# A change to a kernel

A Trainium2 kernel in raw Bass. Each change is traced through the code before it is run; then its result is given, and at the end why.

## The inputs

From the reference program:

~~~python
D_MODEL = 1024
BATCH = 1
SEQ = 512
DEPTH = 1
DEC_BATCH = 8
DEC_SEQ = 8
PAST_LEN = 4096
PAGE_SIZE = 128
HEAD_DIM = 64
N_HEADS_DIFF = 4
DIFF_V_DIM = 2 * HEAD_DIM
N_HEADS_DIL = 8
DIL_PAIRS = ((128, 1), (512, 4), (2048, 16))
WINDOW_MAX = 2048
Q_BLOCK = 128
D_FF = -(-8 * D_MODEL // (3 * 256)) * 256
ROPE_THETA = 10000.0
NORM_EPS = 1e-6
SUBLN_EPS = 1e-5
Q_A_COLS = N_HEADS_DIFF * 2 * HEAD_DIM
V_A_COLS = N_HEADS_DIFF * DIFF_V_DIM
QKV_B_COLS = N_HEADS_DIL * HEAD_DIM
QKV_COLS = 2 * Q_A_COLS + V_A_COLS + 3 * QKV_B_COLS
MIX_WIDTH = V_A_COLS + QKV_B_COLS
SPLIT_POINTS = (Q_A_COLS, 2 * Q_A_COLS, 2 * Q_A_COLS + V_A_COLS,
                2 * Q_A_COLS + V_A_COLS + QKV_B_COLS, 2 * Q_A_COLS + V_A_COLS + 2 * QKV_B_COLS)
SCALE = HEAD_DIM ** -0.5
kernel_name = "hymba_diff_dilated_decode_step"
_drawn_inputs = setup_inputs
def setup_inputs(seed: int = 0) -> dict:
    key = jax.random.key(seed)
    ks = jax.random.split(key, 24)
    f32 = jnp.float32
    n_pages = PAST_LEN // PAGE_SIZE
    n_pool = (5 * DEC_BATCH * n_pages + 3) // 4
    w_buf = min(WINDOW_MAX, PAST_LEN)
    def nrm(k, shape, scale=1.0):
        return scale * jax.random.normal(k, shape, f32)
    page_table = jax.random.permutation(ks[4], n_pool)[:DEC_BATCH * n_pages].reshape(DEC_BATCH, n_pages).astype(jnp.int32)
    return {
        "x_prompt": nrm(ks[0], (BATCH, SEQ, D_MODEL)),
        "x_sample": nrm(ks[1], (DEC_BATCH, DEC_SEQ, D_MODEL)),
        "cache_k_diff": nrm(ks[2], (DEPTH, n_pool, PAGE_SIZE, N_HEADS_DIFF, 2 * HEAD_DIM)),
        "cache_v_diff": nrm(ks[3], (DEPTH, n_pool, PAGE_SIZE, N_HEADS_DIFF, DIFF_V_DIM)),
        "page_table": page_table,
        "state_k_win": nrm(ks[5], (DEPTH, DEC_BATCH, w_buf, N_HEADS_DIL, HEAD_DIM)),
        "state_v_win": nrm(ks[6], (DEPTH, DEC_BATCH, w_buf, N_HEADS_DIL, HEAD_DIM)),
        "norm_attn_g": 1.0 + nrm(ks[7], (DEPTH, D_MODEL), 0.01),
        "w_in": nrm(ks[8], (DEPTH, D_MODEL, QKV_COLS), D_MODEL ** -0.5),
        "lambda_q1": nrm(ks[9], (DEPTH, HEAD_DIM), 0.1),
        "lambda_k1": nrm(ks[10], (DEPTH, HEAD_DIM), 0.1),
        "lambda_q2": nrm(ks[11], (DEPTH, HEAD_DIM), 0.1),
        "lambda_k2": nrm(ks[12], (DEPTH, HEAD_DIM), 0.1),
        "subln_g": 1.0 + nrm(ks[13], (DEPTH, DIFF_V_DIM), 0.01),
        "w_out": nrm(ks[14], (DEPTH, MIX_WIDTH, D_MODEL), MIX_WIDTH ** -0.5),
        "norm_ffn_g": 1.0 + nrm(ks[15], (DEPTH, D_MODEL), 0.01),
        "w_gate": nrm(ks[16], (DEPTH, D_MODEL, D_FF), D_MODEL ** -0.5),
        "w_up": nrm(ks[17], (DEPTH, D_MODEL, D_FF), D_MODEL ** -0.5),
        "w_down": nrm(ks[18], (DEPTH, D_FF, D_MODEL), D_FF ** -0.5),
        "norm_final_g": 1.0 + nrm(ks[19], (D_MODEL,), 0.01),
    }
def setup_inputs(seed=0):
    import zlib
    import numpy as np
    out = dict(_drawn_inputs(seed))
    spreads = {}
    factors = {'norm_attn_g': 5.638,
     'lambda_q1': 6.487,
     'lambda_k1': 8.0,
     'subln_g': 38.311,
     'norm_ffn_g': 32.178,
     'norm_final_g': 31.997,
     'lambda_q2': 8.0,
     'lambda_k2': 8.0}
    for name, (base, spread) in spreads.items():
        noise = np.random.default_rng([zlib.crc32(name.encode()), seed]).standard_normal(out[name].shape)
        drawn = base * np.exp(spread * noise) if base else spread * noise
        out[name] = __import__('jax').numpy.asarray(drawn.astype(out[name].dtype))
    for name, factor in factors.items():
        out[name] = (out[name] * factor).astype(out[name].dtype)
    return out
~~~

## The kernel

This version passes the check below. Parts that the changes do not touch are left out, as marked.

~~~python
import math
import numpy as np
import concourse.bass as bass
from concourse import mybir
F32 = mybir.dt.float32
F32R = mybir.dt.float32r
I32 = mybir.dt.int32
ALU = mybir.AluOpType
ACT = mybir.ActivationFunctionType
AX = mybir.AxisListType
ds = bass.ds
P = 128
D = 1024
KT = D // P
SEQ, DB, DT = 512, 8, 8
NS = DB * DT
NT = SEQ + NS
HALF = NT // 2
NBLK = 5
ROWS = [P, P, P, P, NS]
PAST, PAGE, NPAGES, NPOOL = 4096, 128, 32, 320
WBUF, QKVB = 2048, 512
# ... lines 23 to 32 left out
MINI_W = 2 * NS - 2 * DT
C_COS, C_SIN = 0, NT
C_WMASK = 2 * NT
C_DMASK = C_WMASK + SEQ
C_ID = C_DMASK + SEQ
# ... lines 38 to 44 stand in the diff
    n = sum(((delta >= 0) & (delta <= w) & (delta % d == 0)).astype(np.int64) for w, d in DIL)
    return np.where(n > 0, np.log(np.maximum(n, 1)) / SCALE, NEG).astype(np.float32)
def constants():
    c = np.zeros((P, C_END), np.float32)
    pos = np.concatenate([np.arange(SEQ), PAST + np.arange(NS) % DT]).astype(np.float32)
    inv = (10000.0 ** (-np.arange(32) / 32)).astype(np.float32)
    ang = (pos[:, None] * inv[None, :]).astype(np.float32).T
    for q in range(4):
        c[32 * q:32 * q + 32, C_COS:C_COS + NT] = np.cos(ang)
        c[32 * q:32 * q + 32, C_SIN:C_SIN + NT] = np.sin(ang) * (1 if q % 2 else -1)
    dist = (SEQ - P) + np.arange(P)[:, None] - np.arange(SEQ)[None, :]
    c[:, C_WMASK:C_WMASK + SEQ] = log_count(dist)
    c[:, C_DMASK:C_DMASK + SEQ] = np.where(dist >= 0, 0, NEG)
    c[:, C_ID:C_ID + P] = np.eye(P)
    p = np.arange(P)
# ... lines 60 to 67 stand in the diff
    c[:, C_SEL + 32:C_SEL + 64] = np.where(same, 0, NEG)
    col = np.arange(MINI_W) - (NS - 2 * DT)
    own = (col[None, :] // DT == second[:, None]) & (col[None, :] >= 0)
    new = t[:, None] - col[None, :] % DT
    c[:, C_MINI:C_MINI + MINI_W] = np.where(own & (new >= 0), 0, NEG)
    c[:, C_MINI + MINI_W:C_MINI + 2 * MINI_W] = np.where(own, log_count(new), NEG)
# ... lines 74 to 79 stand in the diff
FIRST = [sum(QUADS[:it]) for it in range(ITEMS)]
KSLOTS = sum(QUADS)
LAG = 8
SLOTS = KSLOTS + LAG + 1
SCOLS = PAST + 2 * NS
WCOLS = WPAGES * P + NS
DENS = 2 * 9 + 4 * 9
def item_of(q):
    it = max(i for i in range(ITEMS) if FIRST[i] <= q)
    return it, q - FIRST[it]
def pages_of(q):
    it, g = item_of(q)
    return 2 if it >= 4 and g == 2 else 4
def is_last(q):
    it, g = item_of(q)
# ... lines 95 to 97 left out
def has_v(t):
    return 0 <= t - LAG < KSLOTS
def col0(it, g):
    return 512 * g + (0 if it < 4 else WCOLS * ((it - 4) % 3))
def mini0(it):
    return PAST + NS * (it % 2) if it < 4 else col0(it, 0) + WPAGES * P
# ... lines 104 to 107 left out
def exps_at(t, i):
    for it in range(ITEMS):
        t0 = FIRST[it] + QUADS[it]
# ... lines 111 to 151 left out
def x_order():
    out = []
    for t in range(SLOTS):
        for i in range(8):
            if i == 4 and has_v(t):
                out.append(("p", t))
            if i == 6 and has_v(t) and is_last(t - LAG):
                out.append(("m", t))
            if i == 6 and has_v(t - 1) and is_last(t - 1 - LAG):
                out.append(("o", item_of(t - 1 - LAG)[0]))
# ... lines 162 to 165 left out
def z_order():
    out = []
    for t in range(SLOTS):
        for i in range(8):
            if i == 4 and has_k(t) and is_last(t):
                out.append(("n", item_of(t)[0]))
# ... lines 172 to 180 left out
def y_order():
    out = []
    for p in range(ATTN):
        n, j = divmod(p, 8)
# ... lines 185 to 196 left out
NORMED = ((0, 2), (2, 3), (3, 4))
HEAD_SCALE_AT = (33, 34, 42, 49)
TURN_AT = (36, 41, 46, 51, 56, 61, 66, 71)
X_NO, Y_NO, Z_NO = x_order(), y_order(), z_order()
EXP_NO = {what: k for k, what in enumerate(w for t in range(SLOTS) for i in range(8) for w in exps_at(t, i))}
# ... lines 202 to 208 stand in the diff
        for i in range(8):
            if i % 4 < pages_of(q):
# ... lines 211 to 221 stand in the diff
BLOCK_OF = ((1, 0), (2, 3))
def product_no(n, j):
    if isinstance(n, int) and (n == 0 and j >= 2 or n == 1 and j < 2):
        return j + 3
    return n * 7 + (j + 1)
# ... lines 227 to 242 left out
def half_end(t, h):
    return PAGE_NO[t, 4 * h + pages_of(t) - 1] + 1
def build(nc, ins, outs):
    from contextlib import ExitStack
    ctx = ExitStack()
    with ctx:
# ... lines 249 to 255 left out
        ident = at("ident", [P, P], region(512))
# ... lines 257 to 271 left out
        page_ids = at("page_ids", [1, DB * NPAGES], region(1024), I32)
        mini_mask = at("mini_mask", [P, C_END - C_MINI], region(1216))
        pt_sb = at("pt_sb", [P, 16, 32], region(2048))
# ... lines 275 to 322 left out
        KR = region(16384)
        k_ring = at("k_ring", [P, 8, 512], KR)
        VR = region(16384)
        v_ring = at("v_ring", [P, 2, 4, 512], VR)
# ... lines 327 to 330 left out
        t_ring = at("t_ring", [P, 2, 4, 512], KT0)
        SB = region(4 * SCOLS)
        s_sb = at("s_sb", [P, SCOLS], SB)
# ... lines 334 to 399 left out
        pden = small[:, 206:214]
        rest = small[:, 190:195]
        prd = [small[:, 214:222], small[:, 351:359]]
        wide = small[:, 222:254]
        turned = small[:, 254:287]
# ... lines 405 to 413 stand in the diff
        main_ps, tr_ps = ps[:, 0:4, :], ps[:, 4:6, :]
        BANKS = ((0, 1, 2), (3, 7, 6))
        M = [ps[:, 0, :], ps[:, 1, :]]
        S = ps[:, 2, :]
        Z = [ps[:, 3, :], ps[:, 6, :]]
        X, Y, O = ps[:, 4, :], ps[:, 5, :], ps[:, 7, :]
# ... lines 420 to 436 left out
        x_full, x_free, y_full, y_free = sem("x_full"), sem("x_free"), sem("y_full"), sem("y_free")
# ... lines 438 to 441 left out
        k_landed = [sem(f"k_landed{i}") for i in range(8)]
        v_landed = [sem(f"v_landed{i}") for i in range(8)]
        t_landed = [sem(f"t_landed{i}") for i in range(8)]
# ... lines 445 to 451 left out
        pv_half = [sem("pv_half0"), sem("pv_half1")]
# ... lines 453 to 484 left out
        ck = ins["cache_k_diff"].rearrange("l n p h d -> (l n) p (h d)")
        cv = ins["cache_v_diff"].rearrange("l n p h d -> (l n) p (h d)")
        sk = ins["state_k_win"].rearrange("l b (p i) h d -> (l b) p i (h d)", i=16)
        sv = ins["state_v_win"].rearrange("l b (p i) h d -> (l b) p i (h d)", i=16)
        C_OUT, C_DOWN, C_ALL = 24, 32, 32 + 16
        N_CONST = 8
        def norm_bank(u, blk, q):
            if u < NBLK:
# ... lines 493 to 516 stand in the diff
            view = w_in.rearrange("p k (s m c) -> p k s m c", s=2, m=3)
            def w_in_chunk(n):
                t = n % 4
                if n >= 3:
                    sp.wait_ge(w_used, n - 2)
                sp.dma_start(w_raw[:, n % 3, :].rearrange("p (k c) -> p k c", c=P),
                             view[:, :, n // 12, kind_of(n), t * P:(t + 1) * P]).then_inc(win_landed[n % 3], 16)
            COPIES = 4
            rows = (WBUF - DT) // COPIES
            def shift_window(name, b, q):
                src = ins["state_" + name].rearrange("l b r h d -> (l b) r (h d)")
                dst = outs[name + "_sample"].rearrange("l b r h d -> (l b) r (h d)")
                sp.dma_start(dst[ds(b, 1), q * rows:(q + 1) * rows, :], src[ds(b, 1), DT + q * rows:DT + (q + 1) * rows, :])\
# ... lines 530 to 532 left out
            def load_x(blk):
                src = x_rows[:, blk, :] if blk < 4 else ins["x_sample"].rearrange("b t d -> (b t) d")
                sp.dma_start(x[0:ROWS[blk], blk, :], src).then_inc(x_in[blk], 16)
            for blk in range(NBLK):
                load_x(blk)
                if blk == 0:
                    sp.dma_start(g_rows[:, :], ins["norm_attn_g"].partition_broadcast(P)).then_inc(norm_in[0], 16)
                    sp.dma_start(ident[:, :], consts[:, C_ID:C_ID + P]).then_inc(norm_in[0], 16)
# ... lines 541 to 549 left out
            sp.dma_start(mini_mask[:, :], consts[:, C_MINI:C_END]).then_inc(const_in, 16)
            sp.dma_start(page_ids[:, :], ins["page_table"].rearrange("b n -> (b n)").unsqueeze(0)).then_inc(const_in, 16)
            def load_pair(n, par, i, w, at_first=False):
                if not at_first:
                    sp.wait_ge(form_low, form_no(LOWS, n - 2, "A22"))
                sp.dma_start(g_raw[:, par, :, :], w[:, :, ds(i * (2 * P), 2 * P)]).then_inc(raw_in[par], 16)
            def c_chunk(n, j, cols, src):
                sp.wait_ge(w_lo_done, n - 1)
                if n < C_DOWN + 2:
                    sp.wait_ge(form_low, form_no(LOWS, 2 * PAIRS - 2 + j, "A22"))
                sp.dma_start(c_raw[:, j, 0:cols * P].rearrange("p (k c) -> p k c", c=P), src).then_inc(w_landed[j], 16)
            ids = {}
# ... lines 562 to 593 stand in the diff
                elif t == KSLOTS + 1:
                    sp.wait_ge(pv_half[h], t - LAG - 1)
                elif t == KSLOTS + 2:
                    sp.wait_ge(scored if h else half_scored, KSLOTS)
                elif t > KSLOTS + 2:
# ... lines 599 to 606 stand in the diff
            def store_k(n):
                T = tile_of(n)
                sp.wait_ge(y_free, Y_NO["t", n] + 1)
                name = "k_diff_prompt" if T < 4 else "k_win_prompt"
                dst = outs[name].rearrange("l o (b p) h d -> p (l o b) (h d)", p=P)
                sp.dma_start(dst[:, :, (T % 4) * P:(T % 4 + 1) * P], k_stage[:, n % 2, :, :]).then_inc(k_stored[n % 2], 16)
            def store_group(g):
                s, keys = g // 2, g % 2 == 0
                sp.wait_ge(y_free, Y_NO["g", g] + 1)
                name, src, done = ("k", ks[:, :], ks_stored) if keys else ("v", v_s[:, s, :], v_stored)
                if s == 0:
                    sp.dma_start(outs[name + "_diff_sample"].rearrange("l b t h d -> (l b t) (h d)"), src).then_inc(done, 16)
                else:
                    dst = outs[name + "_win_sample"].rearrange("l b t h d -> (l b) t (h d)")
                    for b in range(DB):
                        sp.dma_start(dst[b, WBUF - DT:WBUF, :], src[b * DT:(b + 1) * DT, :]).then_inc(done, 16)
                if not keys:
                    dst = outs["v_diff_prompt" if s == 0 else "v_win_prompt"]
                    sp.dma_start(dst.rearrange("l o (b p) h d -> p (l o b) (h d)", p=P),
# ... lines 626 to 628 left out
            def main(p):
                n, j = divmod(p, 8)
# ... lines 631 to 786 left out
        def _(pe):
            def norm_transposes(u, blk):
# ... lines 789 to 794 left out
                for kt in range(KT):
                    src = xn if u < NBLK else xn2
# ... lines 797 to 817 left out
            def turn_tokens(n):
                T = tile_of(n)
                if kind_of(n) == 1:
                    pe.wait_ge(rope_done, rope_no(n + 1))
                    src = kT[:, T, :]
                else:
                    pe.wait_ge(feat_copied, 2 * n + 2)
                    src = feat[:, n % 2, 0:SEQ]
# ... lines 826 to 830 left out
            def turn_group(g):
                s, keys = g // 2, g % 2 == 0
# ... lines 833 to 837 left out
                for f in range(4):
                    src = (k_s if keys else vT_s)[:, 4 * s + f, :]
# ... lines 840 to 885 left out
            def turn_head(g):
# ... lines 887 to 890 left out
                pe.wait_ge(x_free, X_NO["h", g])
# ... lines 892 to 933 left out
            def out_tile(m, kk):
# ... lines 935 to 940 left out
                for k in (2 * kk, 2 * kk + 1):
                    w = slice(k * P, k * P + P)
                    if m == 0:
                        pe.wait_ge(x_free, X_NO["h", k] + 1)
                    for wt, act, at_first in ((o_hi[m % 2][:, w], mix_h, True), (o_hi[m % 2][:, w], mix_l, False),
                                              (o_lo[:, m % 2, w], mix_h, False)):
                        last = nc.tensor.matmul(M[m % 2], wt, act[:, k, :], start=k == 0 and at_first,
                                                stop=k == KT - 1 and act is mix_h and not at_first)
                if kk == 3:
                    last.then_inc(w_used, 1)
            def turn_back_prompt(m):
# ... lines 952 to 956 left out
                for blk in range(4):
                    last = nc.tensor.transpose(Y[:, blk * P:(blk + 1) * P], y_prompt[:, m % 2, blk * P:(blk + 1) * P],
                                               ident[:, :])
# ... lines 960 to 970 left out
            def score_keys(t, h):
                it, g = item_of(t)
                n = pages_of(t)
# ... lines 974 to 985 left out
                last.then_inc(scored if h else half_scored, 1)
            def turn_probs(t):
                it, g = item_of(t - LAG)
                n = pages_of(t - LAG)
# ... lines 990 to 998 stand in the diff
                pe.wait_ge(exp_done, EXP_NO[it, 8] + 1)
                pe.wait_ge(x_free, X_NO["m", t])
                nc.tensor.transpose(X[0:NS, 0:P], s_sb[:, mini0(it):mini0(it) + NS], ident[:, :]).then_inc(x_full, 1)
# ... lines 1002 to 1022 stand in the diff
                pe.wait_ge(x_free, X_NO["m", t] + 1)
                pe.wait_ge(y_free, Y_NO["g", 2 * s + 1] + 1)
                for h in range(2):
                    for f in range(4):
                        last = nc.tensor.matmul(O[32 * f:32 * f + 32, P * h:P * h + P], ptm[:, 32 * f:32 * f + 32],
                                                v_s[:, s, f * P:(f + 1) * P], start=False, stop=True, skip_group_check=True)
# ... lines 1029 to 1039 left out
            def multiply(n, par, j):
# ... lines 1041 to 1049 left out
                elif j == 4:
                    pe.wait_ge(u2_kept, n + 1)
                elif j == 5:
                    pe.wait_ge(p7_kept, n + 1)
                elif j == 6:
                    pe.wait_ge(u4_kept, n + 1)
                for k in range(4):
                    for wt, act, at_first in ((w_h, act_h, True), (w_h, act_l, False), (w_l, act_h, False)):
                        last = nc.tensor.matmul(ps[:, bank, 0:HALF], wt[:, k, :], act[:, k, :],
                                                start=j in (0, 1, 3) and k == 0 and at_first, stop=k == 3 and wt is w_l,
                                                skip_group_check=True)
                last.then_inc(prod_done, 1)
            def turn_output(it):
                pe.wait_ge(o_scaled, it + 1)
                pe.wait_ge(x_free, X_NO["o", it])
                nc.tensor.transpose(X[:, 0:P], o_row[:, :], ident[:, :]).then_inc(x_full, 1)
# ... lines 1066 to 1072 left out
            for t in range(SLOTS):
                for i in range(8):
                    if i == 4 and has_v(t):
                        turn_probs(t)
                    if i == 4 and has_k(t) and is_last(t):
                        score_new_keys(item_of(t)[0])
                    if i == 6 and has_v(t) and is_last(t - LAG):
                        turn_new_probs(t)
                    if i == 6 and has_v(t - 1) and is_last(t - 1 - LAG):
                        turn_output(item_of(t - 1 - LAG)[0])
                    for p in pieces(t, i):
                        main(p)
# ... lines 1085 to 1093 stand in the diff
                        pe.wait_ge(ones_set, 1)
                        pe.wait_ge(sq_s_done, 1)
                        pe.wait_ge(z_free[1], Z_NO["s", 4])
                        nc.tensor.matmul(Z[1][:, 0:4 * NS], ones[:, :], sub_sq_s[:, :, :].rearrange("p g t -> p (g t)"),
                                         start=True, stop=True).then_inc(z_full[1], 1)
# ... lines 1099 to 1103 left out
            def product(n, j, kts, bank, start=True, stop=True, k0=0, split_now=False, halves=range(2)):
                pe.wait_ge(w_lo_done, n + 1)
                for k in range(kts):
                    w = slice(k * P, k * P + P)
                    pair, odd = divmod(k0 + k, 2)
                    if split_now:
                        pe.wait_ge(alo_done, pair + 1)
                    for wt, low, at_first in ((c_hi, False, True), (c_hi, True, False), (c_lo, False, False)):
                        for c in halves:
                            block = BLOCK_OF[odd][c]
                            last = nc.tensor.matmul(
                                main_ps[:, 2 * bank + c, 0:HALF], wt[j][:, w],
                                a_lo[:, pair, block, :] if low else a_hi[pair][:, block, :],
                                start=start and k == 0 and at_first,
# ... lines 1118 to 1120 left out
            def tok_transposes(src, m_done, blks=range(NBLK)):
                for blk in blks:
                    r = ROWS[blk]
                    dst = tr_ps[0:r, 0, blk * P:(blk + 1) * P] if blk < 4 else tr_ps[0:r, 1, 0:P]
                    last = nc.tensor.transpose(dst, src[:, blk * P:blk * P + r], ident[:, :])
                last.then_inc(m_done, 1)
            def turn_back(e, j, first=False):
                pe.wait_ge(e_copied, e + 1)
                if not first:
# ... lines 1130 to 1136 left out
            pe.wait_ge(x_free, len(X_NO))
# ... lines 1138 to 1194 left out
        def _(act):
# ... lines 1196 to 1211 left out
            def split_hi(n):
# ... lines 1213 to 1215 left out
                nc.scalar.activation(w_hi[:, n % 2, :], w_raw[:, n % 3, :], ACT.Copy).then_inc(w_hi_done, 1)
            def copy_tile(n, c):
# ... lines 1218 to 1223 left out
                if c and kind_of(n) == 2:
                    nc.scalar.activation(vT_s[:, tile_of(n), :], M[1][:, SEQ - HALF:HALF], ACT.Copy).then_inc(vs_saved, 1)
                nc.scalar.activation(feat[:, n % 2, c * HALF:(c + 1) * HALF], M[c][:, 0:HALF], ACT.Copy).then_inc(feat_copied, 1)
# ... lines 1227 to 1235 left out
            def evac_tokens(n):
                T = tile_of(n)
                act.wait_ge(y_full, Y_NO["t", n] + 1)
                src = Y.rearrange("p (b c) -> p b c", b=4)
                if kind_of(n) == 1:
                    if T >= 2:
                        act.wait_ge(k_stored[n % 2], 16 * (T // 2))
                    dst = k_stage[:, n % 2, :, :]
                else:
                    dst = v_tok[:, 0:4, T * P:(T + 1) * P]
                nc.scalar.activation(dst, src, ACT.Copy).then_inc(y_free, 1)
            def evac_group(g):
# ... lines 1248 to 1250 left out
                dst = ks[:, :] if g % 2 == 0 else v_s[:, g // 2, :]
                nc.scalar.activation(dst, Y[0:NS, :], ACT.Copy).then_inc(y_free, 1)
# ... lines 1253 to 1260 left out
            def evac_weights(u, c):
# ... lines 1262 to 1265 left out
                nc.scalar.activation(probT[:, u % 2, c, 0:n], Z[c][:, 0:n], ACT.Copy).then_inc(z_free[c], 1)
            def evac_out(T):
                act.wait_ge(pv_done, 4 * T + 4)
                nc.scalar.activation(oT[:, T, :], Y, ACT.Copy).then_inc(y_free, 1)
            def main(p):
# ... lines 1271 to 1288 left out
                elif p >= NORM:
# ... lines 1290 to 1301 left out
                    if r == 12:
                        act.wait_ge(hhi_done, 2 * (NBLK + 3))
                        for kh in range(2):
                            k = slice(4 * kh, 4 * kh + 4)
                            nc.scalar.activation(b1_h[:, k, :], h2[:, k, 0:HALF], ACT.Copy).then_inc(b1_high, 1)
# ... lines 1307 to 1346 left out
            def mix(g):
                act.wait_ge(scores_done, 4 * g + 4)
                act.wait_ge(x_full, X_NO["h", g] + 1)
                nc.scalar.activation(mix_h[:, g, :], X, ACT.Copy, scale=g_sub8 if g < 4 else 1.0).then_inc(mix_hi, 1)
            def out_split_hi(n):
# ... lines 1352 to 1355 left out
                elif n == 25:
                    act.wait_ge(masked, UNITS)
                nc.scalar.activation(o_hi[n % 2][:, :].rearrange("p (k c) -> p k c", c=P),
                                     wo_sb[:, m // 4, :, m % 4 * P:m % 4 * P + P], ACT.Copy).then_inc(w_hi_done, 1)
            def copy_out(m):
# ... lines 1361 to 1363 left out
                nc.scalar.activation(y_prompt[:, m % 2, :], M[m % 2], ACT.Copy).then_inc(e_copied, 1)
            def fetch_q(it):
                if it == 0:
                    act.wait_ge(q_zero, 2)
                else:
                    act.wait_ge(z_full[1], Z_NO["n", it - 1] + 1)
                    act.wait_ge(scored, FIRST[it])
                act.wait_ge(rope_s_done, 4 if it < 4 else rope_no(16))
                t0, col = 4 * (it // 4), 2 * DT * (it % 4)
                src = q_s[:, t0:t0 + 4, col:col + 2 * DT].rearrange("p f (h t) -> p h f t", h=2)
                for b in range(4):
                    for r in range(4 if it else 2):
                        nc.scalar.activation(q_st[32 * b:32 * b + 32, :, :, r, DT * b:DT * b + DT], src[32 * r:32 * r + 32],
                                             ACT.Copy)
                nat = q_nat[:, :, :].rearrange("p f (h c t) -> p h c f t", h=2, c=2)
                for c in range(2):
                    s = slice(64 * c, 64 * c + 64)
                    last = nc.scalar.activation(nat[s, :, c], src[s], ACT.Copy)
                last.then_inc(q_ready, 1)
            def evac_probs(t):
                q = t - LAG
# ... lines 1385 to 1396 stand in the diff
                if it:
                    act.wait_ge(pv_items, it)
                nc.scalar.activation(ptm[:, :], X[0:NS, 0:P], ACT.Copy).then_inc(x_free, 1)
            def exps(it, c):
                act.wait_ge(bias_done, it + 1)
                if 2 <= it < 4:
                    act.wait_ge(den_sum, it - 1)
                half, k = divmod(c, 4)
                if c == 8:
                    part, bias = s_sb[:, mini0(it):mini0(it) + NS], new_bias[:, it:it + 1]
# ... lines 1407 to 1413 stand in the diff
                        part = s_sb[:, at0:at0 + 512 * n].rearrange("p (g m) -> p g m", m=512)[:, :, P * k:P * k + P]
                nc.scalar.activation(part, part, ACT.Exp, scale=SCALE, bias=bias,
                                     accum_out=s_den[:, den0(it) + c:den0(it) + c + 1]).then_inc(exp_done, 1)
            def high_a(n, par):
                act.wait_ge(raw_in[par], raw_count(n, par))
                nc.scalar.activation(a_h[:, :, :], g_raw[:, par, :, 0:P], ACT.Copy).then_inc(form_high, 1)
            def high_s2(n):
                act.wait_ge(form_sum, sum_no(n, "S2"))
                nc.scalar.activation(s2_h[:, :, :], s2_t[:, :, :], ACT.Copy).then_inc(form_high, 1)
            def high_s3(n):
                act.wait_ge(form_sum, sum_no(n, "S3"))
                nc.scalar.activation(s3_h[:, :, :], s3_t[:, :, :], ACT.Copy).then_inc(form_high, 1)
            def high_s1(n):
                act.wait_ge(form_sum, sum_no(n, "S1"))
                nc.scalar.activation(s1_h[:, :, :], s1_t[:, :, :], ACT.Copy).then_inc(form_high, 1)
            def high_a22(n, par):
                act.wait_ge(raw_in[par], raw_count(n, par))
                nc.scalar.activation(a22_h[:, :, :], lhs(par, 1, 1), ACT.Copy).then_inc(form_high, 1)
            def high_s4(n):
                act.wait_ge(form_sum, sum_no(n, "S4"))
                nc.scalar.activation(s4_h[:, :, :], s2_t[:, :, :], ACT.Copy).then_inc(form_high, 1)
            PROMPT, SAMPLES = slice(0, SEQ - HALF), slice(SEQ - HALF, HALF)
            def high_t(t, form, cols):
                act.wait_ge(t_sum, t_sum_no(form, cols is SAMPLES))
                nc.scalar.activation(t[0][:, :, cols], t[2][:, :, cols], ACT.Copy).then_inc(t_high, 1)
            def high_b22(cols):
                act.wait_ge(hhi_done, 4 * NBLK if cols is SAMPLES else 2 * (NBLK + 4))
                nc.scalar.activation(b22[0][:, :, cols], h2[:, 4:8, HALF + cols.start:HALF + cols.stop], ACT.Copy)\
                    .then_inc(t_high, 1)
            def keep(n, par, j, dst, done):
                act.wait_ge(prod_done, product_no(n, j))
                nc.scalar.activation(dst[:, par, :], ps[:, BANKS[par][2 if j == 3 else 0], 0:HALF], ACT.Copy).then_inc(done, 1)
            def c_split_hi(n, j, half, width):
# ... lines 1447 to 1449 left out
                nc.scalar.activation(c_hi[j][:, 0:width], c_raw[:, j, 0:width], ACT.Copy).then_inc(w_hi_done, 1)
# ... lines 1451 to 1545 left out
            def high_act(q, j):
                act.wait_ge(prod_done, product_no(2 * PAIRS - 1, j))
                act.wait_ge(a_done, q + 1)
                nc.scalar.activation(a_hi[q][:, :, :], a[:, q, :, :], ACT.Copy).then_inc(ahi_done, 1)
# ... lines 1550 to 1571 left out
            def copy_e(e, j, chunks, first=False):
# ... lines 1573 to 1575 left out
                nc.scalar.activation(y_feat[:, j, :].rearrange("p (c n) -> p c n", c=2), main_ps[:, 2 * j:2 * j + 2, 0:HALF],
                                     ACT.Copy).then_inc(e_copied, 1)
# ... lines 1578 to 1594 left out
            def squares(cols, sums, blks, done):
                for blk in blks:
                    r = ROWS[blk]
                    act.wait_ge(sumsq_done, done + blk - blks[0])
                    at0 = 2 * NBLK if sums is ss else 0
                    nc.scalar.activation(y_junk[0:r, cols], x[0:r, blk, cols], ACT.Square,
                                         accum_out=sums[0:r, at0 + blk:at0 + blk + 1]).then_inc(sumsq_done, 1)
            def root_and_scale(part, c0, c1, blk):
# ... lines 1603 to 1606 left out
                nc.scalar.activation(xg_rows(blk), xg_rows(blk), ACT.Copy, scale=rstd[:, blk:blk + 1]).then_inc(y_scaled_act, 1)
# ... lines 1608 to 1622 left out
        def _(dve):
# ... lines 1624 to 1633 left out
            def norm_rows(u, blk):
# ... lines 1635 to 1638 left out
                dst, gain = (xn, g_rows) if u < NBLK else (xn2, g_ffn)
# ... lines 1640 to 1664 left out
            def rope(n):
                T = tile_of(n)
                dst, dst_s = (kT, k_s) if kind_of(n) else (qT, q_s)
# ... lines 1668 to 1675 left out
                V.tensor_tensor(dst[:, T, :], feat[:, n % 2, 0:SEQ], rot[:, 0:SEQ], ALU.add).then_inc(rope_done, 1)
# ... lines 1677 to 1758 left out
            def mix(g):
                dve.wait_ge(mix_hi, g + 1)
                hi = mix_h[:, g, :].bitcast(F32)
                if g < 4:
                    V.scalar_tensor_tensor(out=mix_l[:, g, :], in0=X, scalar=g_sub8, in1=hi, op0=ALU.mult, op1=ALU.subtract)\
                        .then_inc(x_free, 1)
                else:
                    V.tensor_tensor(mix_l[:, g, :], X, hi, ALU.subtract).then_inc(x_free, 1)
# ... lines 1767 to 1773 left out
            def turn_page(t, i):
                if not has_k(t) or i % 4 >= pages_of(t):
                    return
                at_load = key_load(t, i)
                dve.wait_ge(k_landed[at_load], K_LANDS[t, at_load])
                if t:
                    dve.wait_ge(scored if i >= 4 else half_scored, t)
                V.transpose(kt_sb[:, i, :], k_ring[:, i, :]).then_inc(kt_done, 1)
            def fetch_first_q():
                dve.wait_ge(q_zero, 2)
                dve.wait_ge(rope_s_done, 4)
                src = q_s[:, 0:4, 0:2 * DT].rearrange("p f (h t) -> p h f t", h=2)
                for b in range(4):
                    for r in (2, 3):
                        last = V.tensor_copy(q_st[32 * b:32 * b + 32, :, :, r, DT * b:DT * b + DT], src[32 * r:32 * r + 32])
                last.then_inc(q_ready_dve, 1)
            def keep_new_scores(t):
                it = item_of(t)[0]
                pair, s = it % 4, it // 4
                dve.wait_ge(z_full[1], Z_NO["n", it] + 1)
                if t >= LAG:
                    dve.wait_ge(x_full, X_NO["p", t] + 1)
                c = mini0(it)
                m = s * MINI_W + (NS - 2 * DT) - 2 * DT * pair
                V.tensor_tensor_reduce(out=s_sb[:, c:c + NS], in0=Z[1][:, 0:NS], in1=mini_mask[:, m:m + NS], scale=1.0,
                                       scalar=-3e38, op0=ALU.add, op1=ALU.max, accum_out=turned[:, 32:33]).then_inc(z_free[1], 1)
            def keep_scores(t):
                it, g = item_of(t)
                n = pages_of(t)
                dve.wait_ge(scored, t + 1)
                if t >= LAG:
                    dve.wait_ge(x_full, X_NO["p", t] + 1)
                if it == 4 and g == 0:
# ... lines 1807 to 1813 stand in the diff
                                                  op0=ALU.add, op1=ALU.max, accum_out=g_max[:, k, g:g + 1])
                last.then_inc(s_evac, 1)
            def blocks(a):
                return a.rearrange("p (k t) -> p k t", t=DT)
            def find_bias(it):
                dve.wait_ge(s_evac, FIRST[it] + QUADS[it])
                dve.wait_ge(z_free[1], Z_NO["n", it] + 1)
                V.tensor_reduce(top4, g_max[:, :, 0:QUADS[it]], AX.X, ALU.max).then_inc(top_step, 1)
                dve.wait_ge(top_step, 3 * it + 1)
                V.tensor_tensor(blocks(wide), top4.unsqueeze(2).to_broadcast([P, 4, DT]), blocks(sel_neg), ALU.add)\
# ... lines 1824 to 1827 left out
                V.tensor_reduce(row_max, turned, AX.X, ALU.max).then_inc(row_max_done, 1)
# ... lines 1829 to 1831 left out
                V.tensor_scalar(spread, sel, new_bias[:, it:it + 1], None, ALU.mult).then_inc(bias_step, 1)
# ... lines 1833 to 1837 left out
                V.tensor_reduce(bias4[it % 2], blocks(spread_t), AX.X, ALU.add).then_inc(bias_done, 1)
            def sum_weights(it):
# ... lines 1840 to 1843 left out
                V.tensor_tensor(blocks(spread), den4.unsqueeze(2).to_broadcast([P, 4, DT]), blocks(sel), ALU.mult)\
# ... lines 1845 to 1848 left out
                V.tensor_reduce(s_sum, spread_t, AX.X, ALU.add).then_inc(den_step, 1)
                dve.wait_ge(den_step, 4 * it + 4)
                V.tensor_tensor(s_sum, s_sum, s_den[:, c0 + 8:c0 + 9], ALU.add).then_inc(den_sum, 1)
            def scale_output(it):
# ... lines 1853 to 1855 left out
                if it < 4:
                    V.tensor_scalar(s_fac, flags[:, 1:3], s_rden, sign, ALU.mult, ALU.mult).then_inc(fac_done, 1)
                else:
                    V.tensor_scalar(s_fac, flags[:, 1:3], s_rden, None, ALU.mult).then_inc(fac_done, 1)
                dve.wait_ge(fac_done, it + 1)
                dve.wait_ge(pv_items, it + 1)
                V.tensor_scalar(o_row[:, :], O[:, 0:P], s_fac[:, 0:1], None, ALU.mult).then_inc(o_first, 1)
                dve.wait_ge(o_first, it + 1)
                V.scalar_tensor_tensor(out=o_row[:, :], in0=O[:, P:2 * P], scalar=s_fac[:, 1:2], in1=o_row[:, :],
                                       op0=ALU.mult, op1=ALU.add).then_inc(o_scaled, 1)
            def write_output(it):
                dve.wait_ge(x_full, X_NO["o", it] + 1)
                V.tensor_copy(o_row[:, :], X[:, 0:P]).then_inc(x_free, 1)
                dve.wait_ge(x_free, X_NO["o", it] + 1)
# ... lines 1870 to 1892 left out
            def low(n, form, dst, src, high):
                dve.wait_ge(form_high, form_no(HIGHS, n, form))
                V.tensor_tensor(dst[:, :, :], src, high[:, :, :].bitcast(F32), ALU.subtract).then_inc(form_low, 1)
# ... lines 1896 to 1934 left out
            V.tensor_reduce(lam_sum, lam_prod[:, :, :], AX.X, ALU.add).then_inc(lam_step, 1)
# ... lines 1936 to 1941 left out
            V.tensor_scalar(sign, flags[:, 0:1], one_lam, 1.0, ALU.mult, ALU.add).then_inc(sign_step, 1)
# ... lines 1943 to 1949 left out
            for t in range(SLOTS):
                for i in range(8):
                    if i == 6 and has_k(t) and is_last(t):
                        keep_new_scores(t)
                    if (t, i) == (KSLOTS + 4, 1):
                        dve.wait_ge(x_full, X_NO["p", KSLOTS + 1] + 1)
# ... lines 1956 to 1960 left out
                    if (t, i) == (KSLOTS + 5, 4):
                        dve.wait_ge(x_full, X_NO["p", KSLOTS + 4] + 1)
# ... lines 1963 to 1966 left out
                    if (t, i) == (KSLOTS + 7, 1):
                        dve.wait_ge(pv_half[1], KSLOTS - 2)
                        dve.wait_ge(hhi_done, 2 * (NBLK + 4))
                        sum_t3(PROMPT)
                    if (t, i) == (KSLOTS + 7, 3):
                        dve.wait_ge(pv_half[1], KSLOTS - 1)
# ... lines 1973 to 2167 left out
def kernel(**inputs):
# ... lines 2169 to 2175 left out
    for name, a in arrays.items():
        ins[name[3:]] = nc.dram_tensor(name, a.shape, mybir.dt.from_np(a.dtype), kind="ExternalInput").ap()
    for name, shape in _OUTS:
        outs[name] = nc.dram_tensor(f"out_{name}", shape, F32, kind="ExternalOutput").ap()
# ... lines 2180 to 2182 left out
~~~

## The check

Each version is built for the chip and then run in the instruction-level simulator with its race detector on. The run must end, and the outputs must be finite and agree with the reference within bounds. A version can fail by a data race, a semaphore race, a deadlock, NaN or inf, wrong values, a read of memory that it has not written, or a refusal by the build. The simulator fills memory that was never written with NaN and refuses most reads of bytes that still belong to an earlier tile.

## Change 1, to the kernel above

~~~diff
--- before.py
+++ after.py
@@ -38,7 +38,7 @@
 C_LW = C_ID + P
 C_MINI = C_LW + WPAGES * 32
 C_FLAGS = C_MINI + 2 * MINI_W
-C_SEL = C_FLAGS + 3
+C_SEL = C_FLAGS + 5
 C_END = C_SEL + 64
 def log_count(delta):
     delta = np.asarray(delta)
@@ -60,8 +60,11 @@
     t, second, b = p % DT, p // 16 % 2, p // DT % 4
     for g in range(3):
         n = 4 if g < 2 else 2
-        k, e = np.arange(32 * n) // n, np.arange(32 * n) % n
-        keys = 16 * (32 * b[:, None] + k) + 4 * g + e if g < 2 else 16 * (96 + k) + 8 + 4 * e + b[:, None]
+        j, x = np.arange(32 * n) // n, np.arange(32 * n) % n
+        if g < 2:
+            keys = 16 * (64 * g + 16 * b[:, None] + j // 2) + 4 * (j % 2) + x
+        else:
+            keys = 16 * (96 + 8 * b[:, None] + j // 4) + 8 + 2 * (j % 4) + x
         c[:, C_LW + P * g:C_LW + P * g + 32 * n] = log_count(WBUF + t[:, None] - keys)
     same = t[:, None] == np.arange(32)[None, :] % DT
     c[:, C_SEL:C_SEL + 32] = same
@@ -74,6 +77,8 @@
     c[:, C_FLAGS] = p % 16 >= DT
     c[:, C_FLAGS + 1] = second == 0
     c[:, C_FLAGS + 2] = second == 1
+    c[:, C_FLAGS + 3] = p < 64
+    c[:, C_FLAGS + 4] = p >= 64
     return c
 ITEMS = 2 * DB // 2
 QUADS = [8] * 4 + [3] * 4
@@ -202,7 +207,13 @@
 def ring_of(t):
     return 1 if t < KSLOTS else (t - KSLOTS) % 3
 def key_load(q, i):
-    return i | 1 if q >= FIRST[4] and pages_of(q) == 4 else i
+    return i | 1 if q >= FIRST[4] else i
+def value_loads(q, h):
+    if pages_of(q) == 4:
+        return range(4 * h, 4 * h + 4)
+    return range(8) if h == 0 else ()
+def value_sem(q, i):
+    return i if pages_of(q) == 4 else i % 4
 def landings():
     seen, k_lands, v_lands = [[0] * 8 for ring in range(3)], {}, {}
     for q in range(KSLOTS):
@@ -211,11 +222,12 @@
                 seen[0][i] += key_load(q, i) == i
                 k_lands[q, i] = 16 * seen[0][i]
     for q in range(KSLOTS):
-        for i in range(8):
-            if i % 4 < pages_of(q):
+        for h in range(2):
+            for i in value_loads(q, h):
+                s = value_sem(q, i)
                 here = seen[ring_of(q + LAG)]
-                here[i] += 1
-                v_lands[q, i] = 16 * here[i]
+                here[s] += 1
+                v_lands[q, s] = 16 * here[s]
     return k_lands, v_lands
 K_LANDS, V_LANDS = landings()
 PAIRS = FT // 2
@@ -405,9 +417,9 @@
         spread = small[:, 287:319]
         spread_t = small[:, 319:351]
         head_r = [ms[:, 5:9], ms[:, 9:13], rms[:, 5:9], rms[:, 9:13]]
-        flags = mini_mask[:, 2 * MINI_W:2 * MINI_W + 3]
-        sel = mini_mask[:, 2 * MINI_W + 3:2 * MINI_W + 35]
-        sel_neg = mini_mask[:, 2 * MINI_W + 35:2 * MINI_W + 67]
+        flags = mini_mask[:, 2 * MINI_W:2 * MINI_W + 5]
+        sel = mini_mask[:, 2 * MINI_W + 5:2 * MINI_W + 37]
+        sel_neg = mini_mask[:, 2 * MINI_W + 37:2 * MINI_W + 69]
         def psum(name, banks):
             return ctx.enter_context(nc.psum_tensor(name, [P, banks, 512], F32))
         ps = psum("ps", 8)
@@ -493,24 +505,29 @@
                 return (tr_ps[:, q], main_ps[:, q], main_ps[:, 2 + q])[blk % 3]
             return (main_ps[:, q], main_ps[:, 2 + q], tr_ps[:, q])[blk % 2 if blk < 4 else 2]
         block = ctx.enter_context(nc.Block())
-        def place_values(queue, q, i, src):
+        def place_page(queue, q, i, src):
             h, k = divmod(i, 4)
-            n = pages_of(q)
-            if n == 4:
-                src = src.rearrange("(b j) c -> j b c", b=4)
-            rows, ring = slice(k, 32 * n, n), ring_of(q + LAG)
+            rows, ring = slice(k, P, 4), ring_of(q + LAG)
             dst = (k_ring[rows, 4 * h:4 * h + 4, :], v_ring[rows, h, :, :], t_ring[rows, h, :, :])[ring]
-            queue.dma_start(dst, src).then_inc((k_landed, v_landed, t_landed)[ring][i], 16)
-        def state_rows(state, q, i):
+            queue.dma_start(dst, src.rearrange("(b j) c -> j b c", b=4)).then_inc((k_landed, v_landed, t_landed)[ring][i], 16)
+        def state_rows(state, q, b):
             it, g = item_of(q)
-            b, k = 2 * (it - 4) + i // 4, i % 4
-            return state[b, :, 4 * g + k, :] if pages_of(q) == 4 else state[b, 96:P, 8 + 4 * k:12 + 4 * k, :]
+            if pages_of(q) == 4:
+                return state[2 * (it - 4) + b, 64 * g:64 * g + 64, 0:8, :]
+            return state[2 * (it - 4) + b, 96:P, 8:16, :]
+        def place_state(queue, q, h):
+            ring = ring_of(q + LAG)
+            for i in value_loads(q, h):
+                s, b = divmod(i, 4)
+                rows = slice(0, P) if pages_of(q) == 4 else slice(64 * s, 64 * s + 64)
+                src = state_rows(sv, q, s).rearrange("(b a) i c -> b a i c", b=4)[b]
+                dst = (k_ring[rows, 4 * h + b, :], v_ring[rows, h, b, :], t_ring[rows, h, b, :])[ring]
+                queue.dma_start(dst, src).then_inc((k_landed, v_landed, t_landed)[ring][value_sem(q, i)], 16)
         def raw_count(n, par):
             return n * 8 + (16 - 8 * par)
         def state_pair(state, q, i):
-            it, g = item_of(q)
-            k = 4 * g + i % 4
-            return state[2 * (it - 4) + i // 4, :, k - 1:k + 1, :]
+            n, k = pages_of(q), i % 4
+            return state_rows(state, q, i // 4).rearrange("p (s x) c -> p s x c", x=n)[:, :, k - 1:k + 1, :]
         @block.sync
         def _(sp):
             consts = ins["consts"]
@@ -562,32 +579,25 @@
             def load_page(keys, q, i):
                 it, g = item_of(q)
                 h, k = divmod(i, 4)
-                n = pages_of(q)
-                if it < 4:
-                    if k == 0 and g % 2 == 0:
-                        first = (2 * it + h) * NPAGES + 4 * g
-                        ids[keys, h] = nc.values_load_multi_w_load_instructions(
-                            page_ids[0:1, first:first + 8], engines=[sp.engine], min_val=0, max_val=NPOOL - 1,
-                            skip_runtime_bounds_check_because="page_table holds numbers of pages in the pool")[1]
-                    src = (ck if keys else cv)[ds(ids[keys, h][4 * (g % 2) + k], 1)].squeeze(0)
+                if k == 0 and g % 2 == 0:
+                    first = (2 * it + h) * NPAGES + 4 * g
+                    ids[keys, h] = nc.values_load_multi_w_load_instructions(
+                        page_ids[0:1, first:first + 8], engines=[sp.engine], min_val=0, max_val=NPOOL - 1,
+                        skip_runtime_bounds_check_because="page_table holds numbers of pages in the pool")[1]
+                src = (ck if keys else cv)[ds(ids[keys, h][4 * (g % 2) + k], 1)].squeeze(0)
+                if keys:
+                    sp.dma_start(k_ring[:, i:i + 1, :].squeeze(1), src).then_inc(k_landed[i], 16)
                 else:
-                    src = state_rows(sk if keys else sv, q, i)
-                if keys:
-                    if n == 2:
-                        src = src.rearrange("p j c -> j p c")
-                    elif it >= 4:
-                        src = state_pair(sk, q, i)
-                    at_first = i - (it >= 4 and n == 4)
-                    sp.dma_start(k_ring[:, at_first:i + 1, :].squeeze(1) if at_first == i else k_ring[:, at_first:i + 1, :], src)\
-                        .then_inc(k_landed[i], 16)
-                else:
-                    place_values(sp, q, i, src)
+                    place_page(sp, q, i, src)
             def load_keys(t, i):
                 if has_k(t) and i % 4 < pages_of(t) and key_load(t, i) == i:
                     if t:
                         last, h = t - 1, i // 4
                         sp.wait_ge(kt_done, PAGE_NO[last, i] + 1 if i % 4 < pages_of(last) else half_end(last, h))
-                    load_page(True, t, i)
+                    if t < FIRST[4]:
+                        load_page(True, t, i)
+                    else:
+                        sp.dma_start(k_ring[:, i - 1:i + 1, :], state_pair(sk, t, i)).then_inc(k_landed[i], 16)
             def load_values(t, h):
                 if t == KSLOTS:
                     sp.wait_ge(kt_done, half_end(KSLOTS - 1, h))
@@ -599,8 +609,11 @@
                     sp.wait_ge(pv_half[h], t - LAG - 2)
                 elif t > LAG:
                     sp.wait_ge(pv_half[h], t - LAG)
-                for k in range(pages_of(t - LAG)):
-                    load_page(False, t - LAG, 4 * h + k)
+                if t - LAG >= FIRST[4]:
+                    place_state(sp, t - LAG, h)
+                else:
+                    for k in range(4):
+                        load_page(False, t - LAG, 4 * h + k)
             sp.wait_ge(const_in, 16 * N_CONST)
             for i in range(8):
                 load_keys(0, i)
@@ -990,9 +1003,9 @@
                 pe.wait_ge(exp_done, EXP_NO[it, 4 * half_of(it, g) + 3] + 1)
                 if X_NO["p", t]:
                     pe.wait_ge(x_free, X_NO["p", t])
-                for k in range(4):
-                    c = col0(it, g) + 32 * n * k
-                    last = nc.tensor.transpose(X[0:32 * n, k * P:(k + 1) * P], s_sb[:, c:c + 32 * n], ident[:, :])
+                for k in range(n):
+                    c = col0(it, g) + P * k
+                    last = nc.tensor.transpose(X[:, k * P:(k + 1) * P], s_sb[:, c:c + P], ident[:, :])
                 last.then_inc(x_full, 1)
             def turn_new_probs(t):
                 it = item_of(t - LAG)[0]
@@ -1002,21 +1015,35 @@
             def weigh_values(t, h):
                 q = t - LAG
                 it, g = item_of(q)
-                rows = 32 * pages_of(q)
                 pe.wait_ge(x_free, X_NO["p", t] + 1)
                 if g == 0 and h == 0 and it:
                     pe.wait_ge(o_scaled, it)
                 ring = ring_of(t)
                 landed = (k_landed, v_landed, t_landed)[ring]
-                for k in range(pages_of(q)):
-                    pe.wait_ge(landed[4 * h + k], V_LANDS[q, 4 * h + k])
+                for i in value_loads(q, h):
+                    pe.wait_ge(landed[i], V_LANDS[q, i])
                 for b in range(4):
-                    values = (k_ring[0:rows, 4 * h + b, :], v_ring[0:rows, h, b, :], t_ring[0:rows, h, b, :])[ring]
+                    values = (k_ring[:, 4 * h + b, :], v_ring[:, h, b, :], t_ring[:, h, b, :])[ring]
                     for f in range(4):
-                        last = nc.tensor.matmul(O[32 * f:32 * f + 32, P * h:P * h + P], pt_sb[0:rows, 4 * f + b, :],
+                        last = nc.tensor.matmul(O[32 * f:32 * f + 32, P * h:P * h + P], pt_sb[:, 4 * f + b, :],
                                                 values[:, f * P:(f + 1) * P],
                                                 start=g == 0 and b == 0 and h == 0, stop=False, skip_group_check=True)
                 last.then_inc(pv_half[h], 1)
+            def weigh_last_values(t):
+                q = t - LAG
+                pe.wait_ge(x_free, X_NO["p", t] + 1)
+                ring = ring_of(t)
+                landed = (k_landed, v_landed, t_landed)[ring]
+                for i in range(4):
+                    pe.wait_ge(landed[i], V_LANDS[q, i])
+                for b in range(4):
+                    values = (k_ring[:, b, :], v_ring[:, 0, b, :], t_ring[:, 0, b, :])[ring]
+                    for f in range(4):
+                        both = [nc.tensor.matmul(O[32 * f:32 * f + 32, P * h:P * h + P], pt_sb[:, 4 * f + b, :],
+                                                 values[:, f * P:(f + 1) * P],
+                                                 start=False, stop=False, skip_group_check=True) for h in range(2)]
+                both[0].then_inc(pv_half[1], 1)
+                both[1].then_inc(pv_half[0], 1)
             def weigh_new_values(t):
                 it = item_of(t - LAG)[0]
                 s = it // 4
@@ -1085,9 +1112,13 @@
                     if i % 4 == 2 and has_k(t):
                         score_keys(t, i // 4)
                     if i == 5 and has_v(t):
-                        weigh_values(t, 0)
+                        if pages_of(t - LAG) == 4:
+                            weigh_values(t, 0)
+                        else:
+                            weigh_last_values(t)
                     if i == 7 and has_v(t):
-                        weigh_values(t, 1)
+                        if pages_of(t - LAG) == 4:
+                            weigh_values(t, 1)
                         if is_last(t - LAG):
                             weigh_new_values(t)
                     if (t, i) == (KSLOTS + 1, 6):
@@ -1385,12 +1416,18 @@
                 act.wait_ge(x_full, X_NO["p", t] + 1)
                 if q:
                     act.wait_ge(pv_half[1], q)
-                r = slice(0, 32 * pages_of(q))
-                nc.scalar.activation(pt_sb[r].rearrange("p m (k t) -> p k m t", k=4),
-                                     X[r].rearrange("p (k m t) -> p k m t", k=4, t=DT), ACT.Copy).then_inc(x_free, 1)
+                    act.wait_ge(pv_half[0], q)
+                if pages_of(q) == 4:
+                    last = nc.scalar.activation(pt_sb[:, :, :].rearrange("p m (k t) -> p k m t", k=4),
+                                                X.rearrange("p (k m t) -> p k m t", k=4, t=DT), ACT.Copy)
+                else:
+                    for h in range(2):
+                        last = nc.scalar.activation(pt_sb[:, :, :].rearrange("p m (k t) -> p k m t", k=4)[:, 2 * h:2 * h + 2],
+                                                    X[:, 0:2 * P].rearrange("p (k m t) -> p k m t", k=2, t=DT), ACT.Copy,
+                                                    scale=flags[:, 3 + h:4 + h])
+                last.then_inc(x_free, 1)
                 if t > KSLOTS and has_v(t + 2):
-                    for k in range(pages_of(q + 2)):
-                        place_values(act, q + 2, 4 + k, state_rows(sv, q + 2, 4 + k))
+                    place_state(act, q + 2, 1)
             def evac_new_probs(t):
                 it = item_of(t - LAG)[0]
                 act.wait_ge(x_full, X_NO["m", t] + 1)
@@ -1407,7 +1444,7 @@
                 else:
                     bias = bias4[it % 2][:, k:k + 1]
                     if it >= 4 and half:
-                        at0 = col0(it, 2) + 64 * k
+                        at0 = col0(it, 2) + P * (k % 2) + 64 * (k // 2)
                         part = s_sb[:, at0:at0 + 64]
                     else:
                         at0, n = col0(it, 4 * half), 4 if it < 4 else 2
@@ -1807,7 +1844,7 @@
                     dve.wait_ge(lw_in, 16)
                 mask = lw[:, P * g:P * g + 32 * n] if it >= 4 else zero.to_broadcast([P, 32 * n])
                 for k in range(4):
-                    c = col0(it, g) + 32 * n * k
+                    c = col0(it, g) + (P * k if n == 4 else P * (k % 2) + 64 * (k // 2))
                     last = V.tensor_tensor_reduce(out=s_sb[:, c:c + 32 * n].rearrange("p (j x) -> p j x", x=n),
                                                   in0=S[:, 32 * n * k:32 * n * (k + 1)].rearrange("p (x j) -> p j x", x=n),
                                                   in1=mask.rearrange("p (j x) -> p j x", x=n), scale=1.0, scalar=-3e38,
~~~

### Trace

1. The hunks in order.
   - Constants: `C_SEL` moves by 2, `keys` is reformed, and two half-partition flags are added.
   - `key_load` pairs two-page slots too. `value_loads`, `value_sem` and `landings` change the semaphore counts.
   - `flags`, `sel` and `sel_neg` move within `mini_mask`.
   - `place_page`, `state_rows`, `place_state` and `state_pair` give new DMA shapes into `k_ring`, `v_ring` and `t_ring`.
   - `load_page`, `load_keys` and `load_values` dispatch to them.
   - `turn_probs` transposes `n` full squares into X.
   - `weigh_values` uses all rows. `weigh_last_values` is new: bank O, `pv_half`.
   - The PE loop picks between the two.
   - `evac_probs` waits on both `pv_half` and masks by flags. `exps` and `keep_scores` use a new s_sb column order for two pages.

2. Constant space. MINI_W = 2*64-16 = 112. `mini_mask` holds 224+5+64 = 293 floats, 1172 bytes, inside `region(1216)`. Slices `+5:+37` and `+37:+69` match C_SEL = C_FLAGS+5. The lw columns are 128+128+64 = 320, as before.

3. Does every wanted key stay covered? Groups 0 and 1 take p 0..63 and 64..127 with i 0..7. Group 2 takes p 96..127 with i 8..15. Distances that are multiples of 16 need key%16 = t < 8, which the first two cover. Distances up to 512 need p at or above 96, where all i are present. The union is the old one, without duplicates.

4. Do K placement and mask agree? For n=4, `state_pair` gives [64, 2, 2, 512] against destination [128, 2, 512]. Partition R = 2p+s and slot x give key 16*(64g+R//2)+4*(R%2)+x. With R = 32b+j this is 16*(64g+16b+j//2)+4*(j%2)+x, the mask line. For n=2, [32, 4, 2, 512] gives R = 4p+s and key 16*(96+8b+j//4)+8+2*(j%4)+x, also the mask line.

5. Are unequal DMA shapes legal? The removed line `src.rearrange("p j c -> j p c")` sent [4,32,512] into [128,512] in the version that passes, so the builder pairs shapes of equal count there. The destination here keeps its partitions in dim 0, which is what the Trainium skill (DMA: Bandwidth & Descriptors) asks of an SBUF side; the split is on the DRAM side. Each source has at most three dims once contiguous ones merge: [64, 2, 1024].

6. Do V rows match the transposed weights? For n=4, i=5: s=1, b=1, source [16,8,512]. Row m = 8a+i' holds key 16*(64g+16+a)+i'. The mask at m = 4j+x has j//2 = m//8 and 4*(j%2)+x = m%8. Equal. For n=2, 64 rows from 64s with m = 8a+i' hold key 16*(96+8b+a)+8+i'; the mask at m = 2j+x agrees.

7. Two-page weights. `keep_scores` puts score block k at P*(k%2)+64*(k//2), and `exps` uses the same start. Blocks fill 0, 128, 64, 192, so 256 columns in all. Two squares are transposed: X[:,0:256], rows 0..63 from k//2=0 and rows 64..127 from k//2=1. `scale_output` picks O[:,0:P] for `second == 0`, so k//2 is the sequence. `evac_probs` writes k slots 2h, 2h+1 with `flags[:, 3+h]`. Both views are [128,2,16,8]. The other sequence's rows become finite times 0, and all 128 rows of X and of the values are written, so no NaN enters.

8. Does ACT read `flags` before it lands? The first read is q=34. ACT has by then passed `bias_done`, behind DVE work on `sel` from the same tile, loaded by the same DMA. `scale_output` reads these flags later still, so no overlay can come earlier.

9. Key semaphores. For q=34, i=1 and i=5 issue loads. `K_LANDS[34,1]` is written when i=1 counts. Pages 0 and 1 both wait on semaphore 1. The reload waits `PAGE_NO[last, i] + 1`, the later page of the pair, so page i-1 is free too. For q=35, i=3 uses `half_end(34,0)`, page 1, after all earlier kt work.

10. Value semaphores. q=34 adds two DMAs each to semaphores 0..3; `V_LANDS` ends at the sum, and the PE waits on that sum. Can an increment of another slot meet it? SP waits `pv_half[0]` before each reload, and the preceding weigh step waited for its landings. The count cannot be borrowed.

11. Ring reuse. KSLOTS = 44; two-page q are 34, 37, 40, 43. t=42 uses v_ring. At t=45 q=37 waits `pv_half[0]` at 36, and q=35 was the last v_ring user. t=48, q=40, waits 38: q=37 is done. t=51, q=43, waits 41. All of these two-page slots use half 0 of v_ring. ACT's `place_state(act, q+2, 1)` gives an empty range for q+2 = 40 and 43; for 39, 41 and 42 its `pv_half[1] >= q` covers slot q-1, the prior ring user.

12. `both[0]` raises `pv_half[1]` before `both[1]` ends. Is anything overwritten under `both[1]`? It reads half 0 of a ring and `pt_sb`. Half 0 reloads wait `pv_half[0]`, carried by the very last matmul. Half 1 is not read. `pt_sb` is guarded by the added `act.wait_ge(pv_half[0], q)`. The printed DVE waits are 42 and 43, slots 41 and 42, both four-page. A later wait at 44 would lie in omitted lines; none is printed.

13. Is there a cycle? `evac_probs(t)` now also needs both halves of q-1, which the PE issues at i=5 or 7 of t-1, before `turn_probs(t)`. Both semaphores gain exactly one per slot. Value DMAs for a two-page slot need only the prior user. None found.

14. X and O. The two ACT copies read X and only the second increments; ScalarE is strict FIFO by the Trainium skill (PSUM — Partial Sum Buffer). `weigh_last_values` never starts a group: g=2 follows g=0, whose h=0, b=0 matmul cleared each quadrant. The fresh `start=False` matmuls accumulate.

15. Weighing. Mappings, counts and guards agree. The riskiest new access is the final matmul's read of v_ring half 0 and `pt_sb` after `pv_half[1]` has risen; `pv_half[0]` on `both[1]`, with ACT's added wait, closes it. Remaining doubt sits in omitted waits on `pv_half[1]` and in the builder's pairing of DMA shapes. A pass is expected.

Verdict before the run: it passes the check (chance of passing: 77 in 100).

### Result

The version passed the check. It also gave the right result on a Trainium2 chip.

## Why change 1 passed

A near version failed with a semaphore race:

~~~text
SemaphoreRace: SP (I-4361) increments semaphore 164:v_landed4 from 544 to 560 and is not ordered after PE (I-10162)'s wait for it >= 544, which can be met by SP (I-4346) (incremented it to 544) and also by this update: on hardware the wait may pass after either.
~~~

From that version to this one (the hunks that bear on the fault; 4 others are left out):

~~~diff
--- before.py
+++ after.py
@@ -211,4 +213,6 @@
         return range(4 * h, 4 * h + 4)
     return range(8) if h == 0 else ()
+def value_sem(q, i):
+    return i if pages_of(q) == 4 else i % 4
 def landings():
     seen, k_lands, v_lands = [[0] * 8 for ring in range(3)], {}, {}
@@ -219,8 +223,10 @@
                 k_lands[q, i] = 16 * seen[0][i]
     for q in range(KSLOTS):
-        for i in (*value_loads(q, 0), *value_loads(q, 1)):
-            here = seen[ring_of(q + LAG)]
-            here[i] += 1
-            v_lands[q, i] = 16 * here[i]
+        for h in range(2):
+            for i in value_loads(q, h):
+                s = value_sem(q, i)
+                here = seen[ring_of(q + LAG)]
+                here[s] += 1
+                v_lands[q, s] = 16 * here[s]
     return k_lands, v_lands
 K_LANDS, V_LANDS = landings()
@@ -517,5 +523,5 @@
                 src = state_rows(sv, q, s).rearrange("(b a) i c -> b a i c", b=4)[b]
                 dst = (k_ring[rows, 4 * h + b, :], v_ring[rows, h, b, :], t_ring[rows, h, b, :])[ring]
-                queue.dma_start(dst, src).then_inc((k_landed, v_landed, t_landed)[ring][i], 16)
+                queue.dma_start(dst, src).then_inc((k_landed, v_landed, t_landed)[ring][value_sem(q, i)], 16)
         def raw_count(n, par):
             return n * 8 + (16 - 8 * par)
@@ -1029,11 +1035,11 @@
                 ring = ring_of(t)
                 landed = (k_landed, v_landed, t_landed)[ring]
-                for i in value_loads(q, 0):
+                for i in range(4):
                     pe.wait_ge(landed[i], V_LANDS[q, i])
                 for b in range(4):
                     values = (k_ring[:, b, :], v_ring[:, 0, b, :], t_ring[:, 0, b, :])[ring]
                     for f in range(4):
-                        both = [nc.tensor.matmul(O[32 * f:32 * f + 32, P * h:P * h + P], pt_sb[64 * h:64 * h + 64, 4 * f + b, :],
-                                                 values[64 * h:64 * h + 64, f * P:(f + 1) * P],
+                        both = [nc.tensor.matmul(O[32 * f:32 * f + 32, P * h:P * h + P], pt_sb[:, 4 * f + b, :],
+                                                 values[:, f * P:(f + 1) * P],
                                                  start=False, stop=False, skip_group_check=True) for h in range(2)]
                 both[0].then_inc(pv_half[1], 1)
~~~

The place most easily broken is the semaphore counting of two-page value slots. `value_loads` returns `range(8)` for `h == 0`, so SP issues all eight DMAs of q=34 behind the wait on `pv_half[0]` alone.

The near version signalled `[ring][i]`. Slots 0 to 33 bring `v_landed4` to 34 * 16 = 544, and q=34 takes it to 560. PE's wait for 544 belongs to q=33, half 1. It likely sits in `weigh_values(t, 1)`, which PE reaches after half 0 has raised `pv_half[0]`. That signal therefore does not order q=34's increment after the half-1 wait, which is what the message reports. The rule comes from the message: an increment that could also satisfy a wait must be ordered after that wait, or after the increments that the wait counted.

`value_sem` returns `i % 4`, so q=34 raises only semaphores 0 to 3, from 544 to 576. q=33's waits on those precede the matmul that raises `pv_half[0]` to 34, the value SP awaits at t=42. PE then waits for the full 576. The same mapping stands in `landings`, `place_state` and the PE wait.

The near version also used 64-row matmuls at rows 0 and 64 into one bank, quadrant by quadrant. The Trainium skill (PSUM — Partial Sum Buffer) calls two row tiles there a collision. Full rows with `flags` masking avoid it. That fault in the near version is not run.

The trace in hindsight. The forecast was right. Step 10 decided it, with the PE waiting on the full sum and the preceding half-0 weighing ordered by `pv_half[0]`. It never said why `value_sem` must fold indices 4 to 7.

Step 10 is false in "SP waits `pv_half[0]` before each reload". Half-1 reloads wait `pv_half[1]`, t=44 waits `kt_done`, and t=46 waits `scored` or `half_scored`. The claim holds for the half-0 load of q=34 at t=42.

The pass settles step 5's doubt on DMA shapes. Step 12 and the closing doubt rested on left-out lines for a later `pv_half[1]` wait; the pass shows no failure there. The trace never weighed row tiles against full rows in bank O.

To carry over. When DMAs of one half are moved under another half's guard, check for each semaphore they raise that the guard orders the increment after the previous slot's wait on that same semaphore, or after the increments which that wait counted, not only that the buffer is free.
